# A change to a kernel

A Trainium2 kernel in Tile. Each change is traced through the code before it is run; then its result is given, and at the end why.

## The inputs

From the reference program:

~~~python
D_MODEL = 1024
BATCH = 1
SEQ = 512
DEPTH = 1
CHUNK = 64
RET_HEADS = 4
RET_QK_DIM = 256
RET_V_DIM = 256
RET_QK = RET_HEADS * RET_QK_DIM
RET_V = RET_HEADS * RET_V_DIM
POOL_WINDOWS = (2, 4, 8, 16)
POOL_GROUPS = 4
POOL_GROUP_DIM = 256
POOL_WIDTH = POOL_GROUPS * POOL_GROUP_DIM
N_BRANCH = 2
IN_WIDTH = 2 * RET_QK + 2 * RET_V + POOL_WIDTH + N_BRANCH * D_MODEL
D_FF = 2816
ROPE_BASE = 10000.0
NORM_EPS = 1e-6
FFN_RES_WEIGHT = 0.5
D_MIX = D_MODEL
D_CONV = D_MIX // 2
CONV_GROUPS = 8
CONV_GROUP_DIM = D_CONV // CONV_GROUPS
CONV_WIDTH = 3
GDN_HEADS = 4
GDN_HEAD_DIM = (D_MIX - D_CONV) // GDN_HEADS
GDN_WIDTH = GDN_HEADS * GDN_HEAD_DIM
GDN_CONV_WIDTH = 4
GDN_CHUNK = 64
D_IN_PROJ = 3 * D_CONV + 4 * GDN_WIDTH + 2 * GDN_HEADS
_drawn_inputs = setup_inputs
def setup_inputs(seed=0):
    out = dict(first_inputs(seed))
    for name, value in second_inputs(seed + 1).items():
        if name != "x":
            out[name + "_2"] = value
    return out
def setup_inputs(seed=0):
    import zlib
    import numpy as np
    out = dict(_drawn_inputs(seed))
    spreads = {}
    factors = {'norm_ffn1': 3.792,
     'norm_mix': 2.679,
     'gate_bias': 8.0,
     'pool_scale': 4.948,
     'norm_ffn2': 5.662,
     'gdn_dt_bias_2': 64.0,
     'gdn_out_norm_2': 3.844,
     'ffn2_norm_2': 3.477,
     'gdn_A_log_2': 8.0}
    for name, (base, spread) in spreads.items():
        noise = np.random.default_rng([zlib.crc32(name.encode()), seed]).standard_normal(out[name].shape)
        drawn = base * np.exp(spread * noise) if base else spread * noise
        out[name] = __import__('jax').numpy.asarray(drawn.astype(out[name].dtype))
    for name, factor in factors.items():
        out[name] = (out[name] * factor).astype(out[name].dtype)
    return out
~~~

## The kernel

This version passes the check below. Parts that the changes do not touch are left out, as marked.

~~~python
import math
from contextlib import ExitStack
import numpy as np
import concourse.bass as bass
import concourse.tile as tile
from concourse import mybir
from concourse._compat import with_exitstack
F32 = mybir.dt.float32
F32R = mybir.dt.float32r
I32 = mybir.dt.int32
AF = mybir.ActivationFunctionType
ALU = mybir.AluOpType
P = 128
T = 512
NT = T // P
D = 1024
KD = D // P
DFF = 2816
KF = DFF // P
EPS = 1e-6
RH = 4
GH = 4
CH = 64
SB = 16
RATE = (2, 3)
ORDER = ((0, 0), (0, 1), (1, 0), (0, 2), (0, 3), (1, 1), (1, 2), (1, 3), (2, 0), (2, 1), (2, 2), (2, 3))
NCH = T // CH
TB = 4
NFIRST = 2
MIXORD = (4, 5, 6, 0, 1, 2, 3, 7)
WINDOWS = (2, 4, 8, 16)
MAGIC = float(0x5F3759DF)
MAGICH = float(0x5F3759DF + 0x3FC00000)
EPSS = (EPS, EPS * EPS, EPS * EPS * P)
VEC_COLS = {}
_n = 0
for _name, _w in (
    ("norm_ffn1", 8), ("norm_mix", 8), ("norm_ffn2", 8), ("norm_final", 8),
    ("ffn1_norm_2", 8), ("mix_norm_2", 8), ("ffn2_norm_2", 8), ("final_norm_2", 8),
    ("gate_bias", 16), ("pool_scale", 8), ("conv_short_w_2", 12), ("conv_out_norm_2", 4),
    ("gdn_conv_w_2", 48), ("gdn_out_norm_2", 1), ("gdn_A_log_2", 4), ("gdn_dt_bias_2", 4),
):
    VEC_COLS[_name] = (_n, _w)
    _n += _w
NVEC = _n
CONST_COLS = {}
_n = 0
for _name, _w in (
    ("ident", 128), ("invc", 4 * 16),
    ("csum", 128), ("clast", 128), ("negmask", 128), ("groups", 128), ("bd", 128), ("ml", 2 * 128),
    ("d16", 16), ("nd16", 16), ("par", 2),
):
    CONST_COLS[_name] = (_n, _w)
    _n += _w
NCONST = _n
NKEEP = CONST_COLS["negmask"][0]
NSUM = CONST_COLS["csum"][0]
def shape_constants():
    c = np.zeros((P, NCONST), np.float32)
    def put(name, a):
        o, w = CONST_COLS[name]
        c[: a.shape[0], o : o + w] = a.reshape(a.shape[0], w)
    i = np.arange(P)
    same = (i[:, None] // CH) == (i[None, :] // CH)
    upper = i[:, None] <= i[None, :]
    put("ident", np.eye(P))
    put("csum", same & upper)
    put("clast", same & ((i[:, None] % CH) == CH - 1))
    put("negmask", np.where(same & upper, 0.0, -1e30))
    put("bd", (i[:, None] // SB) == (i[None, :] // SB))
    put("ml", np.stack([
        ((i[:, None] // (2 * b)) == (i[None, :] // (2 * b)))
        & ((i[:, None] // b) % 2 == 1)
        & ((i[None, :] // b) % 2 == 0)
        for b in (SB, 2 * SB)
    ], 1))
    d16 = (i[:, None] % SB) == np.arange(SB)[None, :]
    put("d16", d16)
    put("nd16", -1.0 * d16)
    put("par", np.stack([(i // SB) % 2 == 0, (i // SB) % 2 == 1], 1))
    put("groups", -1.0 * same)
    invc = np.ones((P, 4, 16))
    for g, w in enumerate(WINDOWS):
        t = np.arange(w - 1)
        invc[:, g, : w - 1] = w / (t + 1.0)
    put("invc", invc)
    half = 128
    inv_freq = (np.float32(10000.0) ** (-np.arange(half, dtype=np.float32) / np.float32(half))).astype(np.float32)
    ang = (np.arange(T, dtype=np.float32)[None, :] * inv_freq[:, None]).astype(np.float32)
    gam = 1.0 - 2.0 ** (-5.0 - np.arange(RH))
    ii = np.arange(T)
    keep = (ii[None, :] // CH) >= (i[:, None] // CH)
    dist = np.abs(ii[None, :] - i[:, None])
    tabs = [np.cos(ang.astype(np.float64)), np.sin(ang.astype(np.float64))]
    for h in range(RH):
        tabs.append(np.where(keep, gam[h] ** dist, 0.0) / 16.0)
    return c, np.stack(tabs).astype(np.float32)
class Steps:
    def __init__(self, gen):
        self.gen, self.done, self.value = gen, False, None
    def step(self):
        if not self.done:
            try:
                next(self.gen)
            except StopIteration as e:
                self.done, self.value = True, e.value
        return self.done
    def result(self):
        while not self.step():
            pass
        return self.value
class Kern:
    def __init__(self, ctx, tc):
        self.ctx, self.tc, self.nc = ctx, tc, tc.nc
        self.n = 0
    def nm(self, s):
        self.n += 1
        return f"{s}_{self.n}"
    def pool(self, ctx, name, psum=False):
        kw = dict(space=bass.MemoryType.PSUM) if psum else {}
        return ctx.enter_context(self.tc.tile_pool(name=name, bufs=1, reuse_waits="tile", **kw))
@with_exitstack
def tile_blocks(ctx: ExitStack, tc: tile.TileContext, ins, out, stop=None):
    nc = tc.nc
    K = Kern(ctx, tc)
    nm = K.nm
    SM = [("sm", 1)]
# ... lines 128 to 130 left out
    wp = K.pool(ctx, "wts")
    tp = K.pool(ctx, "tmp")
    rp = K.pool(ctx, "rows")
    vec = const.tile([P, NVEC], F32, name="vec")
    cst = const.tile([P, NSUM], F32, name="cst")
    ones1 = const.tile([P, 1], F32, name="ones1")
    gcomb = const.tile([P, 8], F32, name="gcomb")
    def vcol(name, i=0, n=1):
        o = VEC_COLS[name][0] + i
        return vec[:, o : o + n]
    def cst_(name):
        o, w = CONST_COLS[name]
        return cst[:, o : o + w]
    h = [hp.tile([P, T], F32, name=f"h{k}") for k in range(KD)]
    nc.vector.memset(ones1, 1.0)
    warm = const.tile([P, 1], F32, name="warm")
    nc.scalar.activation(warm, ones1, AF.Silu)
    nc.scalar.dma_start(vec, ins["vec"])
    nc.scalar.dma_start(cst, ins["cst"][:, :NSUM])
    nc.vector.tensor_tensor(gcomb, vcol("norm_final", 0, 8), vcol("ffn1_norm_2", 0, 8), ALU.mult)
    ident = cst_("ident")
    onesr = const.tile([P, P], F32R, name="onesr")
    nc.scalar.activation(onesr, ones1.to_broadcast([P, P]), AF.Copy, scale=-1.0)
    epsc = const.tile([P, len(EPSS)], F32, name="epsc")
    for i, e in enumerate(EPSS):
        nc.gpsimd.memset(epsc[:, i : i + 1], e)
    def tmp():
        return tp.tile([P, T], F32, name=nm("t"), tag="t", bufs=TB)
    def stmp():
        return tp.tile([P, T], F32, name=nm("s"), tag="s", bufs=3)
    def split(dst_pool, tag, bufs, src, shape=None, scale=None):
        shape = shape or [P, T]
        hi = dst_pool.tile(shape, F32R, name=nm("hi"), tag=tag, bufs=bufs)
        lo = dst_pool.tile(shape, F32R, name=nm("lo"), tag=tag, bufs=bufs)
        split_into(hi, lo, src, scale)
        return hi, lo
    def split_into(hi, lo, src, scale=None):
        if scale is None:
            nc.scalar.activation(hi, src, AF.Copy)
            nc.vector.tensor_tensor(lo, src, hi.bitcast(F32), ALU.subtract)
        else:
            nc.scalar.activation(hi, src, AF.Copy, scale=scale)
            nc.vector.scalar_tensor_tensor(lo, src, scale, hi.bitcast(F32), ALU.mult, ALU.subtract)
    def weights(src, nk, m):
        raw = wp.tile([P, nk, m], F32, name=nm("wr"), tag="wr", bufs=3)
        nc.sync.dma_start(raw, src)
        wh = wp.tile([P, nk, m], F32R, name=nm("wh"), tag="wh", bufs=3)
        wl = wp.tile([P, nk, m], F32R, name=nm("wl"), tag="wl", bufs=3)
        split_into(wh, wl, raw)
        return wh, wl
    def mm3(ps, lh, ll, rh, rl, start, stop):
        nc.tensor.matmul(ps, lh, rh, start=start, stop=False)
        nc.tensor.matmul(ps, lh, rl, start=False, stop=False)
        nc.tensor.matmul(ps, ll, rh, start=False, stop=stop)
    def proj(psp, src, xs, bufs):
        return projs(psp, [src], xs, bufs)[0]
    def projs(psp, srcs, xs, bufs, steps=(), ws=None, order=None):
        n = len(xs)
        ws = ws or [weights(src, n, P) for src in srcs]
        pss = [psp.tile([P, T], F32, name=nm("ps"), tag="mm", bufs=bufs) for _ in srcs]
        order = order or range(n)
        for ks in (order[: n - 1], order[n - 1 :]):
            for (wh, wl), ps in zip(ws, pss):
                for k in ks:
                    mm3(ps, wh[:, k, :], wl[:, k, :], *xs[k], k == order[0], k == order[-1])
                if len(ks) > 1 and steps:
                    steps[0].step()
                    steps = steps[1:]
        return pss
    def rsqrt_cols(src, n, scale):
        v = rp.tile([P, n], F32, name=nm("rv"), tag="rv", bufs=4)
        nc.vector.tensor_scalar(v, src, scale, EPS, ALU.mult, ALU.add)
        return newton(v, n)
    def newton(v, n):
        y = rp.tile([P, n], I32, name=nm("ry"), tag="ry", bufs=4)
        nc.vector.tensor_scalar(y, v.bitcast(I32), 1, None, ALU.logical_shift_right)
        nc.vector.tensor_scalar(y, y, -1.0, MAGIC, ALU.mult, ALU.add)
        a = rp.tile([P, n], F32, name=nm("ra"), tag="ra", bufs=4)
        b = rp.tile([P, n], F32, name=nm("rb"), tag="rb", bufs=12)
        yf = y.bitcast(F32)
        for it in range(3):
            nc.vector.tensor_tensor(a, yf, yf, ALU.mult)
            nc.vector.scalar_tensor_tensor(a, a, -0.5, v, ALU.mult, ALU.mult)
            nc.vector.scalar_tensor_tensor(b, a, 1.5, yf, ALU.add, ALU.mult)
            yf = b
        return b
    def spread(psp, cols, groups=1):
        ps = psp.tile([P, T], F32, name=nm("pb"), tag=SM[0][0], bufs=SM[0][1])
        spread_into(ps, cols, groups)
        return ps
    def spread_into(ps, cols, groups=1):
        m = P // groups
        for t in range(NT):
            for g in range(groups):
                nc.tensor.matmul(ps[g * m : (g + 1) * m, t * P : (t + 1) * P],
                                 cols[:, t, g : g + 1].to_broadcast([P, m]), ident, start=True, stop=True)
    def row_sums(psp, parts, of, tag=None):
        tag, bufs = tag or SM[0]
        ps = psp.tile([P, T], F32, name=nm("pr"), tag=tag, bufs=bufs)
        for j, part in enumerate(parts):
            nc.tensor.matmul(ps, of, part, start=(j == 0), stop=(j == 1))
        return ps
    def newton_rows(src, v, y, a, scale, eps):
        nc.vector.tensor_scalar(v, src, 0.5 * scale, -0.5 * eps, ALU.mult, ALU.add)
        yi = y.bitcast(I32)
        nc.vector.tensor_scalar(yi, v.bitcast(I32), 1, None, ALU.logical_shift_right)
        nc.vector.tensor_scalar(yi, yi, -1.0, MAGICH, ALU.mult, ALU.add)
        for it in range(3):
            nc.scalar.activation(a, y, AF.Square)
            nc.vector.tensor_tensor(a, a, v, ALU.mult)
            nc.vector.scalar_tensor_tensor(y, a, 1.5, y, ALU.add, ALU.mult)
    def rms_rows(psp, src, sq, y, scale, eps):
        parts = [tp.tile([P, T], F32R, name=nm("t"), tag="t", bufs=TB) for _ in range(2)]
        split_into(*parts, src)
        yield
        ps = row_sums(psp, parts, onesr)
        nc.scalar.activation(y, ps, AF.Ln, scale=-scale, bias=epsc[:, EPSS.index(eps) : EPSS.index(eps) + 1])
        nc.scalar.activation(y, y, AF.Exp, scale=-0.5)
        nc.scalar.activation(sq, y, AF.Square, scale=math.sqrt(0.5 * scale))
        nc.vector.scalar_tensor_tensor(sq, ps, -eps / scale, sq, ALU.add, ALU.mult)
        nc.vector.scalar_tensor_tensor(y, sq, 1.5, y, ALU.add, ALU.mult)
        return y
    def col1(cols):
        return cols.rearrange("p (t o) -> p t o", o=1)
    class Prep:
        def __init__(self, gain, gain2=None):
            self.gain, self.gain2 = gain, gain2
            self.xs, self.last = [], []
            self.acc = rp.tile([P, T], F32, name=nm("acc"), tag="acc", bufs=2)
            self.acc2 = rp.tile([P, T], F32, name=nm("acc"), tag="acc", bufs=2) if gain2 is not None else None
        def add(self, k):
            self.add_split(k)
            self.add_squares(k)
        def add_split(self, k):
            self.xs.append(split(xp, "x", 16, h[k], scale=self.gain[:, k : k + 1]))
        def add_squares(self, k, pool=False):
            for acc, scale in ((self.acc, None), (self.acc2, self.gain2)):
                if acc is None:
                    continue
                kw = {} if scale is None else dict(scale=scale[:, k : k + 1])
                sq = acc if k == 0 else stmp()
                if pool:
                    nc.gpsimd.tensor_tensor(sq, h[k], h[k], ALU.mult)
                else:
                    nc.scalar.activation(sq, h[k], AF.Square, **kw)
                if k == KD - 1:
                    self.last.append([acc, sq])
                elif k > 0:
                    (nc.gpsimd if pool else nc.vector).tensor_tensor(acc, acc, sq, ALU.add)
        def scales(self, psp):
            (acc, sq), rest = self.last[0], self.last[1:]
            nc.vector.tensor_tensor(acc, acc, sq, ALU.add)
            for acc2, sq2 in rest:
                nc.vector.scalar_tensor_tensor(acc2, acc, EPS, acc2, ALU.mult, ALU.add)
                nc.vector.tensor_tensor(acc2, acc2, sq2, ALU.add)
            rbs = [rp.tile([P, T], F32, name=nm("rb"), tag="rbig", bufs=2) for _ in self.last]
            gens = [Steps(rms_rows(psp, acc, acc, rb, 1.0 / D, eps))
                    for rb, (acc, _), eps in zip(rbs, self.last, (EPS, EPS * EPS))]
            for g in gens:
                g.step()
# ... lines 291 to 294 left out
    def ffn(xs, get_rb, w_in, w_out, nxt, first=None):
        with ExitStack() as c:
            ap = K.pool(c, nm("act"))
            psp = K.pool(c, nm("psf"), psum=True)
            acts, pend = [], []
            sc = Steps(get_rb(psp))
            for f in range(KF + 1):
                if f < KF:
                    steps = (sc, sc) if f == (0 if first is None else 1) else ()
                    pend.append(projs(psp, [w_in[2 * f], w_in[2 * f + 1]], xs, 6, steps, first if f == 0 else None))
                if f == 0:
                    continue
                rb = sc.result()
                pg, pu = pend.pop(0)
                g = tmp()
                nc.vector.tensor_tensor(g, pg, rb, ALU.mult)
# ... lines 311 to 314 left out
                nc.vector.tensor_tensor(m, g, u, ALU.mult)
                acts.append(split(ap, "a", 2 * KF, m))
            stages = ((0, 8), (8, 16), (16, KF))
            for d in range(KD if nxt is not None else KD - 1):
                ps = psp.tile([P, T], F32, name=nm("ps"), tag="mm", bufs=6)
# ... lines 320 to 328 left out
            if nxt is None:
# ... lines 330 to 332 left out
                for t0 in range(0, T, T // 2):
                    cols = slice(t0, t0 + T // 2)
                    ps = psp.tile([P, T // 2], F32, name=nm("ps"), tag="mm", bufs=6)
# ... lines 336 to 344 left out
    def rb_of(gen):
        return (yield from gen)[0]
    lasts = {}
    def last_add(d):
        sq = stmp()
        if d == 0:
            lasts["acc"] = rp.tile([P, T], F32, name=nm("acc"), tag="acc", bufs=2)
            nc.scalar.activation(lasts["acc"], h[d], AF.Square)
        else:
            nc.scalar.activation(sq, h[d], AF.Square)
            nc.vector.tensor_tensor(lasts["acc"], lasts["acc"], sq, ALU.add)
        nc.scalar.activation(h[d], h[d], AF.Copy, scale=vcol("final_norm_2", d))
    def last_out(psp, op, ps, cols):
# ... lines 358 to 360 left out
        sq = stmp()
        nc.scalar.activation(sq[:, cols], h[d][:, cols], AF.Square)
        yield
        pc = psp.tile([P, n], F32, name=nm("pc"), tag="sm", bufs=1)
# ... lines 365 to 370 left out
        pb = psp.tile([P, n * P], F32, name=nm("pb"), tag="mm", bufs=6)
        for t in range(n):
            nc.tensor.matmul(pb[:, t * P : (t + 1) * P], r[:, t : t + 1].to_broadcast([P, P]), ident, start=True, stop=True)
        rb = rp.tile([P, n * P], F32, name=nm("rb"), tag="rbig", bufs=2)
        nc.scalar.activation(rb, pb, AF.Copy)
        o = [op.tile([P, KD // 2, n * P], F32, name=nm("o"), tag="out", bufs=2) for _ in range(2)]
# ... lines 377 to 387 left out
    def mix1(prep, nxt):
        xs = prep.xs
        w = ins["w_in"]
        with ExitStack() as c:
# ... lines 392 to 394 left out
            with ExitStack() as c2:
# ... lines 396 to 399 left out
                pr = psp.tile([P, NT], F32, name=nm("pr"), tag="sm", bufs=1)
                for t in range(NT):
                    nc.tensor.transpose(pr[:, t : t + 1], rb[:1, t * P : (t + 1) * P], ident[:1, :1])
                rcol = rp.tile([P, NT], F32, name=nm("rcol"))
                nc.vector.tensor_copy(rcol, pr)
                cs = [atp.tile([P, T], F32, name=nm("cs")) for _ in range(2)]
# ... lines 406 to 411 left out
                for hd in range(RH):
                    dec = atp.tile([P, T], F32, name=nm("dec"), tag="dec", bufs=2)
# ... lines 414 to 429 left out
                    vh = atp.tile([P, NT, 256], F32R, name=nm("vh"), tag="v", bufs=4)
                    vl = atp.tile([P, NT, 256], F32R, name=nm("vl"), tag="v", bufs=4)
                    for t in range(NT):
                        pv = psp.tile([P, 256], F32, name=nm("pv"), tag="mm", bufs=4)
# ... lines 434 to 442 left out
                    ph = atp.tile([P, 1280], F32R, name=nm("ph"), tag="p", bufs=2)
                    pl = atp.tile([P, 1280], F32R, name=nm("pl"), tag="p", bufs=2)
                    for j in range(NT):
                        n = T - j * P
                        ps = psp.tile([P, T], F32, name=nm("psc"), tag="at", bufs=3)
# ... lines 448 to 456 left out
                    for e in range(2):
                        ps = proj(psp, w[16 + 2 * hd + e], xs, 4)
                        g = atp.tile([P, T], F32, name=nm("g"), tag="g", bufs=2)
# ... lines 460 to 463 left out
                    for e in range(2):
                        ps = psp.tile([P, T], F32, name=nm("pso"), tag="at", bufs=3)
# ... lines 466 to 470 left out
                        sq, o = stmp(), atp.tile([P, T], F32, name=nm("o"), tag="o", bufs=2)
# ... lines 472 to 477 left out
                    def finish(sqs, os_):
                        pb = sqs[1]
                        yield from rms_rows(psp, sqs[0], sqs[0], pb, 1.0 / 256, EPS)
                        for o in os_:
                            nc.vector.tensor_tensor(o, o, pb, ALU.mult)
                            rets.append(split(rt, "ret", 16, o))
# ... lines 484 to 486 left out
            with ExitStack() as c2:
                pp = K.pool(c2, nm("win"))
                PADC = 16
                pooled = {}
                def mixed(g):
                    if g % 2 == 1:
                        pww[:] = weights(ins["pool_w"][g // 2], 4, 256)
                    wh, wl = pww
                    for dd in range(2):
                        ps = psp.tile([P, T], F32, name=nm("pm"), tag="at", bufs=3)
                        for k in range(2):
                            kk = 2 * (g % 2) + k
                            ds = slice(dd * P, (dd + 1) * P)
                            mm3(ps, wh[:, kk, ds], wl[:, kk, ds], *pooled[2 * g + k], k == 0, k == 1)
                        pouts[2 * g + dd] = split(plp, "po", 16, ps, scale=vcol("pool_scale", 2 * g + dd))
                def merge(d):
                    gts = []
                    for b in range(2):
                        ps = proj(psp, w[32 + 8 * b + d], xs, 4)
                        g = tmp()
                        nc.vector.tensor_tensor(g, ps, rb, ALU.mult)
                        nc.scalar.activation(g, g, AF.Sigmoid, bias=vcol("gate_bias", 8 * b + d))
                        gts.append(g)
                    for b, (src, ys) in enumerate(((ins["w_ret_up"], rets), (ins["w_pool_up"], pouts))):
                        ps = proj(psp, src[d], ys, 4)
                        nc.vector.tensor_tensor(gts[b], gts[b], ps, ALU.mult)
                        if b == 0:
                            yield
                    nc.vector.tensor_tensor(gts[0], gts[0], gts[1], ALU.add)
                    merged.append(split(mgp, "mg", 16, gts[0]))
                merged = []
                merges = [Steps(merge(d)) for d in range(KD)]
                pww = [None, None]
                for g, win in reversed(list(enumerate(WINDOWS))):
# ... lines 521 to 523 left out
                    for e in range(2):
                        a = pp.tile([P, PADC + T], F32, name=nm("pa"), tag="pa", bufs=3)
                        nc.gpsimd.memset(a[:, :PADC], 0.0)
                        ps = projs(psp, [w[24 + 2 * g + e]], xs, 4, fin[:1])[0]
                        fin = fin[1:]
                        nc.vector.tensor_tensor(a[:, PADC:], ps, rb, ALU.mult)
                        cur, s, lo = a, 1, 0
                        while s < win:
                            nxt_t = pp.tile([P, PADC + T], F32, name=nm("pw"), tag="pw", bufs=3)
                            nlo = lo + s
                            eng = nc.vector if 4 * s < win else nc.gpsimd
                            eng.tensor_tensor(nxt_t[:, nlo:], cur[:, nlo:],
                                              cur[:, nlo - s : PADC + T - s], ALU.add)
                            cur, s, lo = nxt_t, 2 * s, nlo
                        nc.gpsimd.tensor_tensor(cur[:, PADC : PADC + win - 1], cur[:, PADC : PADC + win - 1],
                                                cst[:, io : io + win - 1], ALU.mult)
                        m = tmp()
# ... lines 541 to 553 left out
    def mix2(prep, nxt):
        xs = prep.xs
        w = ins["w_mix_in"]
        S = [P, NT, P]
        with ExitStack() as c:
            yp = K.pool(c, nm("yc"))
            yc, os_ = [None] * 4, [None] * GH
            with ExitStack() as c2:
                ep = K.pool(c2, nm("gdn"))
                gp = K.pool(c2, nm("scan"))
                cp = K.pool(c2, nm("gcols"))
                psp = K.pool(c2, nm("psg"), psum=True)
                SM[0] = ("g", 3)
                gcst = cp.tile([P, NCONST - NKEEP], F32, name=nm("gcst"))
                nc.scalar.dma_start(gcst, ins["cst"][:, NKEEP:])
                early = stmp()
                nc.scalar.dma_start(early[:, : 2 * P], ins["cst"][:, NSUM:NKEEP])
                csum, clast = early[:, :P], early[:, P : 2 * P]
                def gk(name, i=0):
                    o, n = CONST_COLS[name]
                    o += i * P - NKEEP
                    return gcst[:, o : o + min(n, P)]
                bdr = cp.tile([P, P], F32R, name=nm("bdr"))
                nc.scalar.activation(bdr, gk("bd"), AF.Copy)
                groups = gk("groups")
                ones2 = cp.tile([P, P], F32, name=nm("ones2"))
                nc.gpsimd.memset(ones2, -1.0)
                def ct(n):
                    return cp.tile([P, n], F32, name=nm("c"), tag=f"c{n}", bufs={4: 9, 8: 4, 16: 10}[n])
                def tile2(tag, bufs):
                    pool = gp if tag in ("kd", "vi", "at", "zu", "wt") else ep
                    return pool.tile(S, F32, name=nm(tag), tag=tag, bufs=bufs)
                def bank(shape=S):
                    return psp.tile(shape, F32, name=nm("pg"), tag="g", bufs=3)
                def flat(x):
                    return x.rearrange("p t c -> p (t c)")
                def th(x):
                    return x.rearrange("p (t q) -> p t q", q=4)
                def hb(x):
                    return x.rearrange("p (o q) -> p o q", o=1).to_broadcast([P, NT, 4])
                def cb(a):
                    return a.rearrange("p (o c) -> p o c", o=1).to_broadcast(S)
                def tb(x):
                    return x.rearrange("p (t o) -> p t o", o=1).to_broadcast(S)
                def tok_sums(parts, n, rhs):
                    ps = bank([P, NT, len(parts) * n])
                    for t in range(NT):
                        for j, s in enumerate(parts):
                            nc.tensor.matmul(ps[:, t, j * n : (j + 1) * n], s[:, t * P : (t + 1) * P], rhs,
                                             start=True, stop=True)
                    return ps
                def spread2(cols, groups=1):
                    ps = bank([P, T])
                    spread_into(ps, cols, groups)
                    return ps
                sc = Steps(prep.scales(psp))
                sc.step()
                wbr = early[:, 2 * P : 2 * P + 64].rearrange("p (k c) -> p k c", c=8)
                nc.sync.dma_start(wbr, ins["w_ba"])
                wbs = cp.tile([P, KD, 16], F32R, name=nm("wbs"))
                split_into(wbs[:, :, :8], wbs[:, :, 8:], wbr)
                pba = psp.tile([P, T], F32, name=nm("pba"), tag="o", bufs=1)
                for k, x_ in enumerate(xs):
                    for j in range(2):
                        nc.tensor.matmul(pba[:16], wbs[:, k, :], x_[j], start=(k == j == 0), stop=(j == 1 and k == KD - 1))
                rb, = sc.result()
                lock, nv, na = [], cp.tile([P, T], F32, name=nm("nv")), cp.tile([P, T], F32, name=nm("na"))
                ny = rp.tile([P, T], F32, name=nm("ny"), tag="rbig", bufs=2)
                def group_sums(of):
                    ps = psp.tile([P, T], F32, name=nm("pr"), tag="mm", bufs=2)
                    nc.tensor.matmul(ps, of, na, start=True, stop=True)
                    return ps
                bas = tmp()
                nc.vector.tensor_tensor(bas[:16], pba[:16], rb[:16], ALU.mult)
                pbt = bank([P, NT, 16])
                for t in range(NT):
                    nc.tensor.transpose(pbt[:, t, :], bas[:16, t * P : (t + 1) * P], ident[:16, :16])
                ba = cp.tile([P, NT, 8], F32, name=nm("ba"))
                nc.scalar.activation(ba, pbt[:, :, :8], AF.Copy)
                nc.vector.tensor_tensor(ba, pbt[:, :, 8:], ba, ALU.add)
                beta, ea, z, g = ct(16), ct(4), ct(16), ct(16)
                nc.scalar.activation(th(beta), ba[:, :, 0:4], AF.Exp, scale=-1.0)
                nc.vector.tensor_scalar(beta, beta, 1.0, None, ALU.add)
                nc.vector.reciprocal(beta, beta)
                nc.scalar.activation(ea, vcol("gdn_A_log_2", 0, 4), AF.Exp)
                nc.vector.tensor_tensor(th(z), ba[:, :, 4:8], hb(vcol("gdn_dt_bias_2", 0, 4)), ALU.add)
                e_, s_, s2, a_ = ct(16), ct(16), ct(16), ct(16)
                nc.vector.scalar_tensor_tensor(e_, z, -1.0, z, ALU.mult, ALU.max)
                nc.scalar.activation(e_, e_, AF.Exp, scale=-1.0)
                nc.vector.tensor_scalar(s_, e_, 2.0, None, ALU.add)
                nc.vector.reciprocal(s_, s_)
# ... lines 645 to 654 left out
                pg = bank([P, 16])
                nc.tensor.matmul(pg, csum, g, start=True, stop=True)
                nc.vector.tensor_copy(gc, pg)
                pg2 = bank([P, 16])
                nc.tensor.matmul(pg2, clast, gc, start=True, stop=True)
                nc.vector.tensor_tensor(gd, pg2, gc, ALU.subtract)
                nc.vector.tensor_scalar(gd, gd, 0.0, None, ALU.min)
                nc.scalar.activation(gd, gd, AF.Exp)
                nc.scalar.activation(eg, gc, AF.Exp)
                def decay(hd):
                    pb = spread2(th(gc)[:, :, hd : hd + 1])
                    gl = ct(8)
                    nc.scalar.activation(gl, pb[:, CH - 1 :: CH], AF.Exp)
                    er = tile2("er", 1)
                    nc.scalar.activation(flat(er), pb, AF.Exp)
                    dec = tile2("dec", 2)
                    for t in range(NT):
                        nc.vector.scalar_tensor_tensor(dec[:, t, :], pb[:, t * P : (t + 1) * P],
                                                       gc[:, 4 * t + hd : 4 * t + hd + 1], gk("negmask"),
                                                       ALU.subtract, ALU.min)
                    nc.scalar.activation(dec, dec, AF.Exp)
                    return gl, er, dec
                def conv(x_, names, i, kw):
                    nt = 12 if kw == 4 else 4
                    y = tmp()
                    nc.scalar.activation(y, x_, AF.Copy, scale=vcol(names, (kw - 1) * nt + i))
                    for s in range(1, kw):
                        nc.vector.scalar_tensor_tensor(y[:, s:], x_[:, : T - s], vcol(names, (kw - 1 - s) * nt + i),
                                                       y[:, s:], ALU.mult, ALU.add)
                    return y
                def gproj(i):
                    wh, wl = weights(w[i], KD, P)
                    ps = psp.tile([P, T], F32, name=nm("ps"), tag="mm", bufs=2)
                    for k, (xh, xl) in enumerate(xs):
                        mm3(ps, wh[:, k, :], wl[:, k, :], xh, xl, k == 0, k == KD - 1)
                        yield
                    return ps
                def chain(hd, q, k, v):
# ... lines 693 to 697 left out
                    kd, ke, vi = tile2("kd", 2), tile2("ke", 2), tile2("vi", 2)
                    nc.vector.tensor_tensor(kd, pk, tb(gdh), ALU.mult)
                    nc.vector.tensor_tensor(ke, pk, tb(egh), ALU.mult)
                    sk = stmp()
                    nc.scalar.activation(sk, k, AF.Square)
                    o = yp.tile([P, T], F32, name=nm("o"), tag="o", bufs=4)
                    nc.scalar.activation(o, q, AF.Square, scale=P * math.sqrt(EPS))
                    yield
                    pq = bank()
# ... lines 707 to 709 left out
                    at = tile2("at", 2)
# ... lines 711 to 733 left out
                    c32 = ep.tile([P, NT, 2 * SB], F32, name=nm("c32"), tag="c32", bufs=2)
# ... lines 735 to 740 left out
                    c16 = ep.tile([P, NT, SB], F32, name=nm("c16"), tag="c16", bufs=2)
# ... lines 742 to 746 left out
                    for eng, part in ((nc.gpsimd, ch_), (nc.vector, cl_)):
                        x_ = ep.tile([P, NT, SB, SB], F32R, name=nm("xx"), tag="xx", bufs=2)
# ... lines 749 to 760 left out
                        nc.gpsimd.tensor_tensor(lk, lt, cb(gk("ml", lv)), ALU.mult)
# ... lines 762 to 764 left out
                    bx = ep.tile([P, NT, SB, SB], F32, name=nm("bx"), tag="bx", bufs=1)
                    for b in range(2):
                        pb = bank([P, NT // 2, SB, SB])
                        nc.tensor.matmul(pb, bdr, xx[0][:, 2 * b : 2 * b + 2], start=True, stop=False)
                        nc.tensor.matmul(pb, bdr, xx[1][:, 2 * b : 2 * b + 2], start=False, stop=True)
                        nc.scalar.activation(bx[:, 2 * b : 2 * b + 2], pb, AF.Copy)
                    zc = ep.tile([P, NT, SB], F32, name=nm("zc"), tag="zc", bufs=2)
                    nc.gpsimd.tensor_copy(zc, gk("d16").rearrange("p (o c) -> p o c", o=1).to_broadcast([P, NT, SB]))
                    yield
                    for i in range(SB - 1):
                        sb = ep.tile([P, NT, SB], F32, name=nm("sb"), tag="sb", bufs=2)
# ... lines 776 to 782 left out
                    nc.vector.tensor_tensor(
                        zu.rearrange("p t (b c) -> p t b c", c=SB),
                        zc.rearrange("p t (o c) -> p t o c", o=1).to_broadcast([P, NT, P // SB, SB]),
                        gk("bd").rearrange("p (o b c) -> p o b c", o=1, c=SB).to_broadcast([P, NT, P // SB, SB]), ALU.mult)
                    yield
                    for lv in range(2):
                        py, pt = bank(), bank()
                        for t in range(NT):
                            nc.tensor.matmul(py[:, t, :], lks[lv][:, t, :], zu[:, t, :], start=True, stop=True)
                        for t in range(NT):
                            nc.tensor.transpose(pt[:, t, :], zu[:, t, :], ident)
# ... lines 794 to 798 left out
                        for t in range(NT):
                            nc.tensor.matmul(pz[:, t, :], zt[:, t, :], y[:, t, :], start=True, stop=True)
                        nc.vector.tensor_tensor(zu, zu, pz, ALU.subtract)
                        yield
                    pw = bank()
                    for t in range(NT):
                        nc.tensor.matmul(pw[:, t, :], ke[:, t, :], zu[:, t, :], start=True, stop=True)
                    wt = tile2("wt", 2)
                    nc.scalar.activation(wt, pw, AF.Copy, scale=-1.0)
                    yield
                    st = gp.tile([P, P], F32, name=nm("st"), tag="st", bufs=2)
                    po = psp.tile([P, T], F32, name=nm("po"), tag="o", bufs=1)
                    for ci in range(NCH):
# ... lines 812 to 815 left out
                        if half == 0:
                            vn = gp.tile([P, P], F32, name=nm("vn"), tag="vn", bufs=3)
                            pv = psp.tile([P, P], F32, name=nm("pv"), tag="s", bufs=2)
                            if ci == 0:
                                for r_ in (slice(0, CH), slice(CH, P)):
                                    nc.tensor.matmul(pv[r_, :], zu[:, t, r_], vi[:, t, :], start=True, stop=(r_.start == 0))
                            else:
                                nc.tensor.matmul(pv, zu[:, t, :], vi[:, t, :], start=True, stop=False)
                        if ci > 0:
                            nc.tensor.matmul(pv[r, :], wt[:, t, r], st, start=False, stop=True)
                        nc.scalar.activation(vn[r, :], pv[r, :], AF.Copy, scale=es[r, t : t + 1])
                        if ci > 1:
                            nc.tensor.matmul(po[:, oc], st, q[:, oc], start=(half == 0), stop=False)
                        yield
                        if half == 1:
                            nc.tensor.matmul(po[:, tc_], vn, at[:, t, :], start=(t == 0), stop=(t > 0))
                        if ci == 1:
                            nc.tensor.matmul(po[:, oc], st, q[:, oc], start=False, stop=True)
                        if ci < NCH - 1:
                            ps_ = psp.tile([P, P], F32, name=nm("pst"), tag="s", bufs=2)
                            nc.tensor.matmul(ps_, kd[r, t, :], vn[r, :], start=True, stop=True)
                            if ci == 0:
                                nc.vector.tensor_copy(st, ps_)
                            else:
                                nc.vector.scalar_tensor_tensor(st, st, gl[:, ci : ci + 1], ps_, ALU.mult, ALU.add)
                        yield
                    while lock:
                        yield
                    lock.append(1)
                    nc.scalar.activation(na, po, AF.Square)
                    nc.gpsimd.tensor_tensor(na, na, o, ALU.add)
                    nc.scalar.activation(o, po, AF.Copy)
                    yield
                    pr = group_sums(ones2)
                    newton_rows(pr, nv, ny, na, 1.0 / P, EPS * EPS * P)
                    nc.vector.scalar_tensor_tensor(o, o, vcol("gdn_out_norm_2"), ny, ALU.mult, ALU.mult)
                    lock.pop()
                    os_[hd] = o
                def short_end(i, yy):
                    while lock:
                        yield
                    lock.append(1)
                    nc.scalar.activation(na, yy, AF.Square)
                    yield
                    pr = group_sums(groups)
                    newton_rows(pr, nv, ny, na, 1.0 / 64, EPS)
                    nc.vector.scalar_tensor_tensor(yy, yy, vcol("conv_out_norm_2", i), ny, ALU.mult, ALU.mult)
                    lock.pop()
                    yc[i] = yy
                chains, waiting = [], []
                def qkv_of(hd):
                    qkv = [None] * 3
                    for s in (1, 0, 2):
                        ps = yield from gproj(12 + 4 * s + hd)
                        x_ = tmp()
                        nc.vector.tensor_tensor(x_, ps, rb, ALU.mult)
                        y = conv(x_, "gdn_conv_w_2", 4 * s + hd, 4)
                        o = (gp if s == 0 else ep).tile([P, T], F32, name=nm("qkv"), tag="q" if s == 0 else "kv", bufs=3)
                        nc.scalar.activation(o, y, AF.Silu)
                        qkv[s] = o
                    waiting.append(Steps(chain(hd, *qkv)))
                def short_of(i):
                    pa = yield from gproj(4 + i)
# ... lines 879 to 887 left out
                    yy = yp.tile([P, T], F32, name=nm("yy"), tag="yy", bufs=4)
                    nc.vector.tensor_tensor(yy, pc_, y, ALU.mult)
                    shorts.append(Steps(short_end(i, yy)))
                def z_of(hd):
                    ps = yield from gproj(24 + hd)
                    zz = gp.tile([P, T], F32, name=nm("z"), tag="z", bufs=1)
                    nc.vector.tensor_tensor(zz, ps, rb, ALU.mult)
                    nc.scalar.activation(zz, zz, AF.Silu)
                    while os_[hd] is None:
                        yield
                    nc.vector.tensor_tensor(os_[hd], os_[hd], zz, ALU.mult)
                def main():
                    for f, i in ORDER:
                        yield from (qkv_of, short_of, z_of)[f](i)
                shorts = []
                for n, _ in enumerate(main()):
                    shorts[:] = [ch for ch in shorts if not ch.step()]
                    if n % RATE[1] < RATE[0]:
                        chains[:] = [ch for ch in chains if not ch.step()]
                    while waiting and len(chains) < 2:
                        chains.append(waiting.pop(0))
                while chains or shorts:
                    for cs in (chains, shorts):
                        cs[:] = [ch for ch in cs if not ch.step()]
            SM[0] = ("sm", 1)
            ysp = K.pool(c, nm("ys"))
            psp = K.pool(c, nm("pso"), psum=True)
            ys = [split(ysp, "ys", 16, y) for y in yc + os_]
            wm = ins["w_mix_out"]
# ... lines 917 to 921 left out
    def dump():
        for k in range(KD):
            nc.sync.dma_start(out[k * P : (k + 1) * P, :], h[k])
    def gain(name):
        return vcol(name, 0, 8)
    prep = Prep(gain("norm_ffn1"))
    first = []
    for k in range(KD):
        nc.sync.dma_start(h[k], ins["x"][k * P : (k + 1) * P, :])
        if k in (0, 3):
            first.append(weights(ins["ffn1_w_in"][len(first)], KD, P))
        prep.add_split(k)
    def first_scale(psp, p=prep):
        for k in range(KD):
            p.add_squares(k, pool=(k < 4))
        return (yield from p.scales(psp))[0]
# ... lines 938 to 946 left out
    ffn(prep.xs, lambda psp, p=prep: rb_of(p.scales(psp)), ins["ffn2_w_in"], ins["ffn2_w_out"], nxt)
    prep, nxt = nxt, Prep(gain("mix_norm_2"))
    def scale_residual(psp, p=prep):
        ra, rab = yield from p.scales(psp)
        for k in range(KD):
            nc.vector.scalar_tensor_tensor(h[k], h[k], vcol("norm_final", k), ra, ALU.mult, ALU.mult)
        return rab
# ... lines 954 to 961 left out
    ffn(prep.xs, lambda psp, p=prep: rb_of(p.scales(psp)), ins["ffn2_w_in_2"], ins["ffn2_w_out_2"], None)
def _tiles(w):
    k, n = w.shape
    return np.ascontiguousarray(
        w.reshape(k // P, P, n // P, P).transpose(2, 1, 0, 3).reshape(n // P, P, k)
    )
def _cols(v):
    return np.asarray(v).reshape(-1, P).T
# ... lines 970 to 998 left out
def kernel(**inputs):
    import concourse.bacc as _bacc
    from concourse.bass_utils import run_bass_kernel_spmd as _run
    nc, arrays = build(inputs)
    r = _run(nc, [arrays], core_ids=[0])
    return np.ascontiguousarray(r.results[0]["out_dram"].T)[None]
def build(inputs, stop=None):
# ... lines 1006 to 1009 left out
    for name, a in lay.items():
        arrays[f"in_{name}"] = a
        ap = nc.dram_tensor(f"in_{name}", a.shape, mybir.dt.from_np(a.dtype), kind="ExternalInput").ap()
# ... lines 1013 to 1015 left out
    out = nc.dram_tensor("out_dram", (D, T), F32, kind="ExternalOutput").ap()
# ... lines 1017 to 1022 left out
~~~

## The check

Each version is built for the chip and then run in the instruction-level simulator with its race detector on. The run must end, and the outputs must be finite and agree with the reference within bounds. A version can fail by a data race, a semaphore race, a deadlock, NaN or inf, wrong values, a read of memory that it has not written, or a refusal by the build. The simulator fills memory that was never written with NaN and refuses most reads of bytes that still belong to an earlier tile. Tile gives a tile its slot at its first write; tiles of one tag take their slots in the order in which the code first writes them, while other ready work may be reordered; a deadlock over slots is found when the kernel is built.

## Change 1, to the kernel above

~~~diff
--- before.py
+++ after.py
@@ -620,7 +620,7 @@
                 lock, nv, na = [], cp.tile([P, T], F32, name=nm("nv")), cp.tile([P, T], F32, name=nm("na"))
                 ny = rp.tile([P, T], F32, name=nm("ny"), tag="rbig", bufs=2)
                 def group_sums(of):
-                    ps = psp.tile([P, T], F32, name=nm("pr"), tag="mm", bufs=2)
+                    ps = psp.tile([P, T], F32, name=nm("pr"), tag="o", bufs=1)
                     nc.tensor.matmul(ps, of, na, start=True, stop=True)
                     return ps
                 bas = tmp()
~~~

### Trace

1. The diff has one hunk. In `group_sums`, the PSUM tile `pr`, shape [P, T] F32 (2 KiB, one bank), moves from `tag="mm", bufs=2` to `tag="o", bufs=1`. Its matmul, its operand `na` and both callers, `chain` and `short_end`, are unchanged.

2. Space: `psg` holds `g` 3, `mm` 2, `o` 1, `s` 2, which is 8 banks. `pr` is as large as the `o` tiles, so the sum stays 8. The Trainium skill's PSUM page gives 8 banks of 2 KiB, so it fits exactly. The operands of the matmul are legal as before, with output in PSUM.

3. Tag `o` in `psp` now serves `pba`, each chain's `po`, and every `pr`. `pba` is last read by `nc.vector.tensor_tensor(bas[:16], pba[:16], rb[:16], ALU.mult)`, before any chain exists. It closes there. (`o` in `yp` is another pool.)

4. Can a chain block itself? `po` is last read by `nc.scalar.activation(na, po, AF.Square)` and `nc.scalar.activation(o, po, AF.Copy)`. Only after the next `yield` comes `pr = group_sums(ones2)`. Alone, `pr` waits for two reads that need nothing from `pr`. That case closes.

5. Can `short_end` write its `pr` while some `po` is live? `po` is first written in `ci == 1`, `half == 1`, by `nc.tensor.matmul(po[:, tc_], vn, at[:, t, :], ...)`, after that trip's first yield. Numbering scan segments from 0, two per trip, this is segment 3. A middle trip, ci = 4, is segments 8 and 9 and keeps adding to `po`. The last trip, ci = 7, ends with segment 15. The Squares read is segment 16 and the chain's own `pr` is segment 17. So `po` is live over segments 3 to 16.

6. The driver: each `gproj` yields 8 times, so `qkv_of` takes 24. Chain 0 joins at n = 24 and chain 1 at n = 48, stepping when `n % 3 < 2`. First steps are n = 25 and n = 49. `short_of(0)` follows; its body is partly left out. The 12 conv tiles before index 12 suggest three projections per short, 24 yields, so its `short_end` joins at n = 72. It takes its lock and writes `na` at n = 72, and calls `group_sums` at n = 73, before the chain steps of that trip.

7. Steps taken by then: chain 0 has 1 + 30 + 1 = 32 and chain 1 has 1 + 14 + 1 = 16. Let Y be the yields before the scan. `po` is live in code order from step Y+4 until step Y+17. Chain 0 covers the short's `pr` for Y from 15 to 28; chain 1 covers it for Y from 0 to 12. Printed yields give at least 6, and the 15-trip `for i in range(SB - 1)` loop, partly left out, likely adds one each. That puts Y in the twenties. Only 13, 14 or above 28 would miss this first meeting.

8. What happens in such a meeting? The short has traced `activation(na, yy, AF.Square)`, then the matmul reading `na` into `pr`. `pr` follows `po` in tag `o`, so with one slot its matmul waits for all readers of `po`. The Python `lock` is popped at trace time and orders no slot release.

9. The release of `po` needs `nc.scalar.activation(na, po, AF.Square)`. `na` is one tile made once by `cp.tile`, so this later write must wait until the short's matmul has read the old `na`. That matmul waits for `po`'s slot. The cycle is: short's matmul → slot `o` → Square of `po` → old `na` read by the short's matmul. Reordering other ready work cannot break it.

10. Do two chains meet too? Chain 1 lags chain 0 by 24 trips, 16 steps, while from `po`'s first write to the chain's `pr` is 14. On that count chain 0's `pr` precedes chain 1's `po`, so this pair closes. Later, chain 2 and chain 3 can show the same 32 and 16 steps when short 1 ends near n = 144, which repeats the meeting of step 7.

11. Values and races: the formula is unchanged and `start=True` opens each `pr`, so no stale accumulation arises. Tile orders slot reuse. No earlier failure is found.

12. Weighing: the failure is the closed wait between the single `o` slot and the shared `na`, found while the kernel is built. The left-out yields leave some doubt about the exact meeting, but nearly all plausible counts hit it. The forecast is a deadlock.

Verdict before the run: it deadlocks (chance of passing: 6 in 100).

### Result

The version deadlocked.

~~~text
DeadlockException: Deadlock detected!
Tile pr_2114_11991 (needed by I-11992, InstMatmult from kernel.py::624) is waiting for a slot of tag 'o' of pool 'psg_1888' (bufs=1); all of that tag's slots are held by po_2046_11726.
Tile kd_2247_12593 (needed by I-12596, InstTensorTensor from kernel.py::699) is waiting for a slot of tag 'kd' of pool 'scan_1886' (bufs=2); all of that tag's slots are held by kd_2028_11654, kd_2166_12255.
Tile at_2254_12619 (needed by I-12620, InstTensorTensor from kernel.py::711) is waiting for a slot of tag 'at' of pool 'scan_1886' (bufs=2); all of that tag's slots are held by at_2035_11680, at_2172_12278.
Tile pg_2284_12727 (needed by I-12728, InstMatmult from kernel.py::756) is waiting for a slot of tag 'g' of pool 'psg_1888' (bufs=3); all of that tag's slots are held by pg_2246_12588, pg_2253_12614, pg_2271_12687.
Tile vi_2249_12595 (needed by I-12692, InstTensorTensor from kernel.py::732) is waiting for a slot of tag 'vi' of pool 'scan_1886' (bufs=2); all of that tag's slots are held by vi_2030_11656, vi_2168_12257.
Tile z_2399_13371 (needed by I-13372, InstTensorTensor from kernel.py::894) is waiting for a slot of tag 'z' of pool 'scan_1886' (bufs=1); all of that tag's slots are held by z_2394_13336.
Tile ps_2408_13416 (needed by I-13417, InstMatmult from kernel.py::182) is waiting for a slot of tag 'mm' of pool 'psg_1888' (bufs=2); all of that tag's slots are held by ps_2398_13346, ps_2403_13381.
Tile wh_2442_13565 (needed by I-13567, InstActivation from kernel.py::169) is waiting for a slot of tag 'wh' of pool 'wts' (bufs=3); all of that tag's slots are held by wh_2406_13412, wh_2429_13489, wh_2432_13495.
Tile wr_2462_13680 (needed by I-13681, InstDMACopy from kernel.py::176) is waiting for a slot of tag 'wr' of pool 'wts' (bufs=3); all of that tag's slots are held by wr_2441_13563, wr_2448_13602, wr_2455_13641.
If the tiles on a line above must be live at the same time, raise bufs= for their tag or give some of them another tag.
[cut]
~~~

## Trying a fix

Step 9 has this cycle: pr_2114_11991, needed by matmul I-11992, waits for tag 'o' of psg_1888 (bufs=1), held by po_2046_11726, whose closing Square must overwrite the shared na. The lock should cover po's whole life. The later lines likely follow; the message is cut.

~~~diff
--- before.py
+++ after.py
@@ -828,4 +828,8 @@
                             nc.tensor.matmul(po[:, oc], st, q[:, oc], start=(half == 0), stop=False)
                         yield
+                        if ci == 1:
+                            while lock:
+                                yield
+                            lock.append(1)
                         if half == 1:
                             nc.tensor.matmul(po[:, tc_], vn, at[:, t, :], start=(t == 0), stop=(t > 0))
@@ -840,7 +844,4 @@
                                 nc.vector.scalar_tensor_tensor(st, st, gl[:, ci : ci + 1], ps_, ALU.mult, ALU.add)
                         yield
-                    while lock:
-                        yield
-                    lock.append(1)
                     nc.scalar.activation(na, po, AF.Square)
                     nc.gpsimd.tensor_tensor(na, na, o, ALU.add)
~~~

With the lock taken before po's first write at ci == 1 and popped after newton_rows, no other pr or po enters tag 'o' between them, whatever the left-out yields count. PSUM stays at 8 banks. The risk is a shifted order: shorts wait longer, but tag 'yy' has 4 slots for 4 shorts, and a chain that pauses at ci == 1 has already read its pv. A second slot cycle seems unlikely. Chance of passing: 86 in 100.

The patched version passed the check.

The run confirms that covering `po` with the lock removes this cycle and that no other slot cycle or race appears; the patched version was not run on a chip. It cures the fault and keeps `pr` in tag "o". It gives up tracing any `short_end` Square between a chain's trip at `ci == 1` and its pop, though the single slot already made its `pr` wait. It also holds the other chain at its own `ci == 1` until that pop; the single slot already made that chain's `po` wait. The exact count of left-out yields stays unproven.

## Why change 1 failed

The rule, from the code and the message: when all slots of a tag are held, the release that would free one must not depend on an instruction that is itself waiting for a slot of that tag. Here the tag has one slot. The old `lock` guarded `na` only after the scan, so a short could take it while `po` was live. Before the change `pr` used tag "mm", so `po` never blocked it.

On a chip. The build stops while the instructions are being ordered, so no program exists and nothing reaches a chip.

The trace in hindsight. Step 9 decided it. Step 4 rightly cleared a chain that meets only itself. The recounts hold: 32 and 16 chain steps by n = 72, `po` live over segments 3 to 16, six printed yields, Y from 15 to 28 for chain 0.

Steps 6 and 7 rested on left-out lines: three projections per short, and Y "in the twenties". The result settles that a `pr` meets a held `po`. Name order supports chain 0: `at_2035` precedes `po_2046` by only 11 names, too few for one chain's 15 `sb` tiles, so that `at` is likely chain 1's. That puts Y at likely 18 or more. Which routine owns `pr_2114` stays likely `short_end`. In tag `o` the message names only `pr_2114_11991` as waiting, so it does not test the repeat near n = 144 in step 10. The patched version passes without depending on any of these counts, since its lock spans `po` from before its first write.

To carry over. When a tile moves into a tag whose slots can all be held, list what each current holder needs before its last read, and check whether a shared scratch tile such as `na` makes that read wait for the newcomer. A Python lock taken while tracing does not cover a holder that is live outside the lock.
